# Hybrid S5 and convolution mixer, attention, and retrieved-expert layers

A Trainium2 kernel in raw Bass, and a series of changes to it. Each change is traced through the code, then its result is given.

In `hybrid_mixer`, PE projects the normalised input in `NZ` = 12 tiles, and Vector and Pool build the rotation tables `ec` and `es` by doubling. A loop over `NST` = 16 state tiles then has PE form input products in `bank[0]` to `bank[3]`, Vector rotate them in `rot` and scan them into `st`, Pool and Vector multiply `st` by the tables into `pr`, and PE project `pr` into `bank[4]` and `bank[5]`. `st` and `pr` have two slots, chosen by `k % 2`. Between state tiles PE accumulates a 31-tap convolution in `bank[6]` and `bank[7]` from `vpad` and a ring of eight `diag` slots that Scalar fills, both kept as a high and a low part. Counting semaphores order all of this, within an engine as well as between engines.

## The inputs

The reference program's inputs, by name, type and shape:

~~~text
x: float32 [1, 512, 1024]
norm_mix: float32 [2, 1024]
norm_ffn: float32 [2, 1024]
norm_final: float32 [1024]
mix_w_in: float32 [1, 1024, 1536]
s5_lambda_re: float32 [1, 32, 64]
s5_lambda_im: float32 [1, 32, 64]
s5_log_step: float32 [1, 32]
s5_b_re: float32 [1, 32, 64, 16]
s5_b_im: float32 [1, 32, 64, 16]
s5_c_re: float32 [1, 32, 16, 64]
s5_c_im: float32 [1, 32, 16, 64]
s5_d: float32 [1, 32, 16]
s5_w_glu: float32 [1, 512, 512]
conv_dw_w: float32 [1, 31, 512]
conv_dw_b: float32 [1, 512]
conv_ln_g: float32 [1, 512]
conv_ln_b: float32 [1, 512]
mix_w_out: float32 [1, 1024, 1024]
attn_w_qkv: float32 [1, 1024, 1280]
attn_b_qkv: float32 [1, 1280]
attn_sinks: float32 [1, 16]
attn_w_o: float32 [1, 1024, 1024]
peer_w_q: float32 [2, 1024, 2048]
peer_sub_keys: float32 [2, 8, 2, 128, 128]
peer_u: float32 [2, 16384, 1024]
peer_v: float32 [2, 16384, 1024]
~~~

## The kernel

This version passes the check below. Parts that the changes do not touch are left out, as marked.

~~~python
import concourse.bass as bass
from concourse import mybir
from concourse.alu_op_type import AluOpType
from contextlib import ExitStack
import math
import numpy as np
P = 128
F32 = mybir.dt.float32
I32 = mybir.dt.int32
U32 = mybir.dt.uint32
F32R = mybir.dt.float32r
ALU = AluOpType
ACT = mybir.ActivationFunctionType
AX_X = mybir.AxisListType.X
SEQ, DM = 512, 1024
NB = SEQ // P
KD = DM // P
EPS = 1e-6
S5_W, S5_G, S5_H, S5_P = 512, 32, 16, 64
NST = S5_G * S5_P // P
UT = S5_W // P
CONV_K = 31
NH, NKV, HD, ROT = 16, 2, 64, 8
QKV = (NH + 2 * NKV) * HD
NEG = -1.0e30
PH, PK, TOPK = 8, 128, 16
NEXP = PK * PK
NQT = 2 * PH
class Chain:
    def __init__(self, eng, sem):
        self.eng, self.sem, self.n = eng, sem, 0
    def link(self, ins):
        self.n += 1
        ins.then_inc(self.sem, 1)
        self.eng.wait_ge(self.sem, self.n)
class Sems:
    def __init__(self, nc, ctx, tag):
        self.nc, self.ctx, self.tag, self.made = nc, ctx, tag, []
    def __call__(self, name):
        s = self.nc.alloc_semaphore(self.tag + name)
        self.made.append(s)
        return s
    def block(self):
        self.ctx.callback(self.clear)
        return self.ctx.enter_context(self.nc.Block())
    def clear(self):
        self.nc.clear_and_free_semaphores(self.made)
        self.nc.all_engine_barrier()
def bc(ap, shape):
    return ap.broadcast_to(shape)
class Norm:
    def __init__(self, sem, tag, x, h, hT, stat, g, tp, ident):
        self.x, self.h, self.hT, self.stat, self.g, self.tp, self.ident = x, h, hT, stat, g, tp, ident
        self.squares, self.mean_ready = sem(tag + "_squares"), sem(tag + "_mean_ready")
# ... lines 55 to 83 left out
    def act_take(self, act, b):
        for n in (2 * b, 2 * b + 1):
            act.wait_ge(self.turned, n + 1)
            half = n % 2
            act.copy(self.hT[:, 4 * half:4 * half + 4, b * P:(b + 1) * P], self.tp[half]).then_inc(self.hT_ready, 1)
# ... lines 89 to 94 left out
def hybrid_mixer(nc, D, x, h, hT, low, stat, ident, loaded, iota):
    with ExitStack() as ctx:
        def sb(name, shape, dt=F32):
            return ctx.enter_context(nc.sbuf_tensor(name, shape, dt))
# ... lines 99 to 101 left out
        PAD = CONV_K - 1
# ... lines 103 to 107 left out
        g = gsg[:, :, :].rearrange("p a t -> p (a t)")
        ec = sb("m0_ec", [P, NST, SEQ])
        w_out = ec[:, :, :].rearrange("p (k two) t -> p k (two t)", two=2)
        es = sb("m0_es", [P, NST, SEQ])
        work = sb("m0_work", [P, 16, SEQ])
        tmp_c = work[:, 0:4, :].rearrange("p a t -> p (a t)")
        tmp_s = work[:, 4:8, :].rearrange("p a t -> p (a t)")
        rot = work[:, 0:4, :]
        st = work[:, 4:8, :].rearrange("p (b r) t -> p b r t", b=2)
        pr = work[:, 8:16, :].rearrange("p (b r) t -> p b r t", b=2)
        diag = [sb("m0_diag", [P, 8, P], F32R), diag_lo]
        bT = sb("m0_bT", [P, 2, UT, P])
        cT = sb("m0_cT", [P, 2, NST, 32])
        cc = sb("m0_cc", [P, 3, NST, 32])
        sp = sb("m0_sp", [P, 3, NST])
        pv = sb("m0_pv", [P, 40, NST])
        pw = sb("m0_pw", [P, 2, 9, NST])
        dcol = sb("m0_dcol", [P, 4, UT])
        cw = sb("m0_cw", [P, UT, CONV_K])
        cw_hi, cw_lo = sb("m0_cw_hi", [P, UT, CONV_K], F32R), sb("m0_cw_lo", [P, UT, CONV_K])
        ones = sb("m0_ones", [P, P])
        bank = [ctx.enter_context(nc.psum_tensor(f"m0_ps{i}", [P, SEQ], F32)) for i in range(8)]
# ... lines 130 to 140 left out
        s_coef = sem("c_scaled")
        s_z = sem("z_tile_done")
        s_zact, s_zdve = sem("z_tile_taken_by_act"), sem("z_tile_taken_by_dve")
        s_sg, s_pad = sem("gate_sigmoid_ready"), sem("pad_zeroed")
        s_v = sem("input_products_ready")
        s_vused = sem("input_products_taken")
        s_state = sem("states_scanned")
        s_pd, s_pp = sem("products_by_dve"), sem("products_by_pool")
        s_h = sem("states_rotated")
        s_vlo, s_cw = sem("conv_input_split"), sem("taps_split")
        s_cmm = sem("state_tile_projected")
        s_yd, s_yg = sem("y_with_skip_ready"), sem("y_gelu_ready")
        s_diag = sem("tap_diagonal_ready")
        s_tap = sem("tap_done")
        s_cv = sem("conv_tile_taken")
        s_ones = sem("ones_ready")
        s_mean, s_cen, s_sq = sem("mean_ready"), sem("centred_ready"), sem("centred_squared")
# ... lines 158 to 164 left out
        N = Norm(sem, "n", x, h, hT, stat, g, tp, ident[:, :])
        tp2 = [bank[i][:, :].rearrange("p (a b) -> p a b", a=4) for i in range(2)]
        N2 = Norm(sem, "n2", x, h, hT, stat, g, tp2, ident[:, :])
        NZ = 12
        zcol = [0, 1, 2, 3] + [c for i in range(UT) for c in (8 + i, 4 + i)]
# ... lines 170 to 172 left out
        def skip(dve, c):
            dve.wait_ge(s_cmm, 4 * (c + 1))
            dve.scalar_tensor_tensor(yg[:, c, :], uT[:, c, :], dcol[:, 0, c:c + 1], bank[4 + c % 2][:, :],
                                     ALU.mult, ALU.add).then_inc(s_yd, 1)
        @block.sync
        def _(sp_):
            for b in range(NB):
                sp_.dma_start(x[:, b, :], D["x"][b * P:(b + 1) * P, :]).then_inc(s_x[b], 16)
            sp_.dma_start(ident[:, :], D["ident"]).then_inc(loaded, 16)
            sp_.dma_start(g, D["g_mix"][0:1, :].to_broadcast([P, DM])).then_inc(N.g_loaded, 16)
            for dst, src in ((sp[:, :, :], D["s5_scal"]), (bT[:, :, :, :], D["s5_bT"]), (cT[:, :, :, :], D["s5_cT"]),
                             (dcol[:, :, :], D["chan_cols"]), (cw[:, :, :], D["conv_w"])):
                sp_.dma_start(dst, src).then_inc(s_par, 16)
            for n in range(NZ + 2):
                if n >= 4:
                    sp_.wait_ge(s_wuse, n - 3)
                slot = wring[:, n % 4, :]
                if n < NZ:
                    dst, src = slot.rearrange("p (k c) -> p k c", k=KD), win[zcol[n]]
                else:
                    dst, src = slot.rearrange("p (k c) -> p k c", k=2), wglu[:, 2 * (n - NZ):2 * (n - NZ) + 2, :]
                sp_.dma_start(dst, src).then_inc(s_win[n % 4], 16)
            sp_.wait_ge(s_h, 2 * NST)
            sp_.dma_start(w_out, D["w_out"].rearrange("(k p) c -> p k c", p=P)).then_inc(s_wout, 16)
            sp_.wait_ge(s_sout, UT)
            sp_.dma_start(g, D["g_ffn"][0:1, :].to_broadcast([P, DM])).then_inc(N2.g_loaded, 16)
        @block.gpsimd
        def _(pool):
            pool.memset(ones[:, :], 1.0 / S5_W).then_inc(s_ones, 1)
            pool.iota(iota[:, :], pattern=[[1, TOPK]], base=0, channel_multiplier=0,
                      allow_small_or_imprecise_dtypes=True).then_inc(s_iota, 1)
            pool.wait_ge(s_iota, 1)
            pool.wait_ge(s_par, 80)
            pool.tensor_copy(cw_hi[:, :, :], cw[:, :, :]).then_inc(s_cw, 1)
            pool.wait_ge(s_cw, 1)
            pool.tensor_tensor(cw_lo[:, :, :], cw[:, :, :], cw_hi[:, :, :], ALU.subtract).then_inc(s_cw, 1)
            pool.wait_ge(s_cw, 2)
            ch = Chain(pool, s_poolc)
            pool.wait_ge(s_pow, 1)
            pool.wait_ge(s_first, 2)
            for j in range(9):
                n = 1 << j
                for a, m in ([(0, n)] if n <= 128 else [(o, 128) for o in range(0, n, 128)]):
                    t = tmp_s[:, 0:NST * m].rearrange("p (k t) -> p k t", k=NST)
                    pc = bc(pw[:, 0, j, :].unsqueeze(2), [P, NST, m])
                    ps = bc(pw[:, 1, j, :].unsqueeze(2), [P, NST, m])
                    pool.wait_ge(s_ec, j)
                    pool.wait_ge(s_es, j)
                    pool.tensor_tensor(es[:, :, n + a:n + a + m], es[:, :, a:a + m], pc, ALU.mult).then_inc(s_poolc, 1)
                    pool.tensor_tensor(t, ec[:, :, a:a + m], ps, ALU.mult).then_inc(s_poolc, 1)
                    ch.n += 2
                    pool.wait_ge(s_poolc, ch.n)
                    ch.link(pool.tensor_tensor(es[:, :, n + a:n + a + m], es[:, :, n + a:n + a + m], t, ALU.add))
                pool.sem_inc(s_es, 1)
            for k in range(NST):
                if k >= 2:
                    pool.wait_ge(s_cmm, k - 1)
                pool.wait_ge(s_state, 2 * k + 1)
                pool.tensor_tensor(pr[:, k % 2, 1, :], st[:, k % 2, 0, :], es[:, k, :], ALU.mult).then_inc(s_pp, 1)
                pool.wait_ge(s_state, 2 * k + 2)
                pool.tensor_tensor(pr[:, k % 2, 3, :], st[:, k % 2, 1, :], es[:, k, :], ALU.mult).then_inc(s_pp, 1)
                pool.tensor_tensor(pr[:, k % 2, 2, :], st[:, k % 2, 1, :], ec[:, k, :], ALU.mult).then_inc(s_pp, 1)
                pool.wait_ge(s_pd, k + 1)
                pool.wait_ge(s_pp, 3 * (k + 1))
                for o, a, op in ((0, 3, ALU.subtract), (2, 1, ALU.add)):
                    pool.tensor_tensor(pr[:, k % 2, o, :], pr[:, k % 2, o, :], pr[:, k % 2, a, :], op).then_inc(s_h, 1)
        @block.scalar
        def _(act):
            for b in range(NB):
                N.act_sums(act, b, s_x[b], 16)
                if b:
                    N.act_take(act, b - 1)
            N.act_take(act, NB - 1)
            act.wait_ge(s_sin_in, 1)
            act.activation(pv[:, 20, :], pv[:, 15, :], ACT.Sin).then_inc(s_sin, 1)
            act.activation(pv[:, 21, :], pv[:, 15, :], ACT.Sin, scale=0.5).then_inc(s_sin, 1)
            for n in range(UT):
                act.wait_ge(s_z, n + 1)
                act.copy(uT[:, n, :], bank[n % 4][:, :]).then_inc(s_zact, 1)
            for i in range(UT):
                act.wait_ge(s_z, 4 + 2 * i + 1)
                if i >= 2:
                    act.wait_ge(s_zdve, i - 1)
                act.activation(gsg[:, i % 2, :], bank[(4 + 2 * i) % 4][:, :], ACT.Sigmoid).then_inc(s_zact, 1)
            act.wait_ge(s_z, NZ)
            for part in range(2):
                act.activation(vpad[part][:, :, 0:PAD], bc(ident[:, 0:PAD].unsqueeze(1), [P, UT, PAD]), ACT.Copy,
                               scale=0.0).then_inc(s_pad, 1)
            def take_conv(i):
                act.wait_ge(s_tap, CONV_K * (i + 1))
                act.activation(cv[:, i, :], bank[6 + i % 2][:, :], ACT.Identity, bias=dcol[:, 1, i:i + 1]).then_inc(s_cv, 1)
            def gelu(i):
                act.wait_ge(s_yd, i + 1)
                act.activation(yg[:, i, :], yg[:, i, :], ACT.Gelu).then_inc(s_yg, 1)
            act.wait_ge(s_cw, 2)
            for q in range(UT * CONV_K):
                if q >= 8:
                    act.wait_ge(s_tap, q - 7)
                for part, c in ((0, cw_hi), (1, cw_lo)):
                    act.activation(diag[part][:, q % 8, :], ident[:, :], ACT.Copy,
                                   scale=c[:, q // CONV_K, q % CONV_K:q % CONV_K + 1].bitcast(F32)).then_inc(s_diag, 1)
                if q >= CONV_K and q % CONV_K == 3:
                    take_conv(q // CONV_K - 1)
                if q in (74, 102):
                    gelu((74, 102).index(q))
            take_conv(UT - 1)
            gelu(2)
            gelu(3)
            for i in range(UT):
                act.wait_ge(s_cen, i + 1)
                act.activation(rot[:, i, :], cv[:, i, :], ACT.Square).then_inc(s_sq, 1)
            for i in range(UT):
                act.wait_ge(s_glu, i + 1)
                if i >= 2:
                    act.wait_ge(s_sout, i - 1)
                act.activation(gsg[:, i % 2, :], bank[i % 4][:, :], ACT.Sigmoid).then_inc(s_gs, 1)
            act.wait_ge(s_vr, 1)
            act.activation(st[:, 0, 0, :], st[:, 0, 1, :], ACT.Sqrt).then_inc(s_sd, 1)
            for i in range(UT):
                act.wait_ge(s_yn, i + 1)
                act.activation(hT[:, 4 + i, :], cv[:, i, :], ACT.Silu, bias=dcol[:, 3, i:i + 1],
                               scale=dcol[:, 2, i:i + 1]).then_inc(s_lnout, 1)
            N2.act_all(act, s_xr, [2, 4, 6, 8])
        @block.vector
        def _(dve):
            ch = Chain(dve, s_chain)
            def V(i):
                return pv[:, i, :]
            def ts(o, a, s1, s2, op0, op1=ALU.bypass):
                ch.link(dve.tensor_scalar(o, a, s1, s2, op0, op1))
            def tt(o, a, b, op):
                ch.link(dve.tensor_tensor(o, a, b, op))
            def stt(o, a, s, b, op0, op1):
                ch.link(dve.scalar_tensor_tensor(o, a, s, b, op0, op1))
            MAGIC = 12582912.0
            def exp_small(o, a, n, r, t):
                ts(t, a, -87.0, 88.0, ALU.max, ALU.min)
                ts(n, t, 1.0 / math.log(2.0), MAGIC, ALU.mult, ALU.add)
                ts(n, n, MAGIC, None, ALU.subtract)
                stt(r, n, -0.693359375, t, ALU.mult, ALU.add)
                stt(r, n, 2.12194440e-4, r, ALU.mult, ALU.add)
# ... lines 314 to 327 left out
            ts(V(10), V(9), 1.0 / (2 * math.pi), MAGIC, ALU.mult, ALU.add)
            ts(V(11), V(10), MAGIC, None, ALU.subtract)
            c1 = 6.28125
            c2 = float(np.float32(2 * math.pi - c1))
# ... lines 332 to 334 left out
            stt(V(14), V(11), -c3, V(13), ALU.mult, ALU.add)
            dve.tensor_scalar(V(15), V(14), 3.1415925, -3.1415925, ALU.min, ALU.max).then_inc(s_sin_in, 1)
            dve.wait_ge(s_sin, 2)
            stt(V(22), V(21), -2.0, V(21), ALU.mult, ALU.mult)
            ts(pw[:, 0, 0, :], V(22), 1.0, None, ALU.add)
            ts(pw[:, 1, 0, :], V(20), 1.0, None, ALU.mult)
            for j in range(8):
                tt(V(23), pw[:, 0, j, :], pw[:, 0, j, :], ALU.mult)
                tt(V(24), pw[:, 1, j, :], pw[:, 1, j, :], ALU.mult)
                tt(pw[:, 0, j + 1, :], V(23), V(24), ALU.subtract)
                stt(pw[:, 1, j + 1, :], pw[:, 0, j, :], 2.0, pw[:, 1, j, :], ALU.mult, ALU.mult)
            dve.memset(ec[:, :, 0:1], 1.0).then_inc(s_first, 1)
            dve.memset(es[:, :, 0:1], 0.0).then_inc(s_first, 1)
            dve.sem_inc(s_pow, 1)
            dve.wait_ge(s_first, 2)
            for j in range(9):
                n = 1 << j
                for a, m in ([(0, n)] if n <= 128 else [(o, 128) for o in range(0, n, 128)]):
                    t = tmp_c[:, 0:NST * m].rearrange("p (k t) -> p k t", k=NST)
                    pc = bc(pw[:, 0, j, :].unsqueeze(2), [P, NST, m])
                    ps = bc(pw[:, 1, j, :].unsqueeze(2), [P, NST, m])
                    dve.wait_ge(s_es, j)
                    dve.tensor_tensor(ec[:, :, n + a:n + a + m], ec[:, :, a:a + m], pc, ALU.mult).then_inc(s_chain, 1)
                    dve.tensor_tensor(t, es[:, :, a:a + m], ps, ALU.mult).then_inc(s_chain, 1)
                    ch.n += 2
                    dve.wait_ge(s_chain, ch.n)
                    tt(ec[:, :, n + a:n + a + m], ec[:, :, n + a:n + a + m], t, ALU.subtract)
                dve.sem_inc(s_ec, 1)
            ts(V(25), V(5), -1.0, None, ALU.add)
# ... lines 364 to 375 left out
            tt(V(34), V(27), lim, ALU.mult)
            tt(V(35), V(33), V(34), ALU.subtract)
            tt(V(37), V(35), V(32), ALU.mult)
            kr = bc(V(36).unsqueeze(2), [P, NST, 32])
            ki = bc(V(37).unsqueeze(2), [P, NST, 32])
            tt(cc[:, 1, :, :], cT[:, 1, :, :], ki, ALU.mult)
            tt(cc[:, 2, :, :], cT[:, 0, :, :], kr, ALU.mult)
            tt(cc[:, 0, :, :], cc[:, 2, :, :], cc[:, 1, :, :], ALU.subtract)
            tt(cc[:, 1, :, :], cT[:, 0, :, :], ki, ALU.mult)
            tt(cc[:, 2, :, :], cT[:, 1, :, :], kr, ALU.mult)
            stt(cc[:, 2, :, :], cc[:, 2, :, :], -1.0, cc[:, 1, :, :], ALU.mult, ALU.subtract)
            dve.sem_inc(s_coef, 1)
            for i in range(UT):
                dve.wait_ge(s_zact, UT + i + 1)
                dve.wait_ge(s_z, 4 + 2 * i + 2)
                dve.tensor_tensor(cv[:, i, :], bank[(5 + 2 * i) % 4][:, :], gsg[:, i % 2, :], ALU.mult)\
                   .then_inc(s_zdve, 1)
                dve.wait_ge(s_zdve, i + 1)
                dve.tensor_copy(vpad[0][:, i, PAD:], cv[:, i, :]).then_inc(s_vlo, 1)
            dve.wait_ge(s_vlo, UT)
            for i in range(UT):
                dve.tensor_tensor(vpad[1][:, i, PAD:], cv[:, i, :], vpad[0][:, i, PAD:], ALU.subtract)\
                   .then_inc(s_vlo, 1)
            dve.wait_ge(s_es, 9)
            for k in range(NST):
                mag = bc(pv[:, 5, k:k + 1], [P, SEQ])
                vre, vim = bank[2 * (k % 2)], bank[2 * (k % 2) + 1]
                dve.wait_ge(s_v, k + 1)
                dve.tensor_tensor(rot[:, 0, :], vre[:, :], ec[:, k, :], ALU.mult).then_inc(s_chain, 1)
                dve.tensor_tensor(rot[:, 1, :], vim[:, :], es[:, k, :], ALU.mult).then_inc(s_chain, 1)
                if k:
                    dve.wait_ge(s_state, 2 * k)
                dve.tensor_tensor(rot[:, 2, :], vim[:, :], ec[:, k, :], ALU.mult).then_inc(s_chain, 1)
                dve.tensor_tensor(rot[:, 3, :], vre[:, :], es[:, k, :], ALU.mult).then_inc(s_chain, 1)
                dve.wait_ge(s_chain, ch.n + 2)
                dve.tensor_tensor(rot[:, 0, :], rot[:, 0, :], rot[:, 1, :], ALU.add).then_inc(s_chain, 1)
                dve.wait_ge(s_chain, ch.n + 4)
                dve.tensor_tensor(rot[:, 2, :], rot[:, 2, :], rot[:, 3, :], ALU.subtract).then_inc(s_chain, 1)
                dve.sem_inc(s_vused, 1)
                dve.wait_ge(s_chain, ch.n + 5)
                if k >= 2:
                    dve.wait_ge(s_pp, 3 * (k - 1))
                dve.tensor_tensor_scan(st[:, k % 2, 0, :], mag, rot[:, 0, :], 0.0, ALU.mult, ALU.add).then_inc(s_state, 1)
                dve.wait_ge(s_chain, ch.n + 6)
                dve.tensor_tensor_scan(st[:, k % 2, 1, :], mag, rot[:, 2, :], 0.0, ALU.mult, ALU.add).then_inc(s_state, 1)
                ch.n += 6
                if k >= 2:
                    dve.wait_ge(s_cmm, k - 1)
                dve.wait_ge(s_state, 2 * k + 1)
                dve.tensor_tensor(pr[:, k % 2, 0, :], st[:, k % 2, 0, :], ec[:, k, :], ALU.mult).then_inc(s_pd, 1)
                if k % 4 == 2 and k > 2:
                    skip(dve, k // 4 - 1)
            skip(dve, UT - 1)
            dve.wait_ge(s_mean, 1)
            for i in range(UT):
                dve.tensor_tensor(cv[:, i, :], cv[:, i, :], bank[6][:, :], ALU.subtract).then_inc(s_cen, 1)
            for i in range(UT):
                dve.wait_ge(s_gs, i + 1)
                dve.tensor_tensor(hT[:, i, :], yg[:, i, :], gsg[:, i % 2, :], ALU.mult).then_inc(s_sout, 1)
            dve.wait_ge(s_var, 1)
            dve.tensor_scalar(st[:, 0, 1, :], bank[7][:, :], EPS, None, ALU.add).then_inc(s_vr, 1)
            dve.wait_ge(s_sd, 1)
            dve.reciprocal(st[:, 1, 0, :], st[:, 0, 0, :]).then_inc(s_rs, 1)
            dve.wait_ge(s_rs, 1)
            for i in range(UT):
                dve.tensor_tensor(cv[:, i, :], cv[:, i, :], st[:, 1, 0, :], ALU.mult).then_inc(s_yn, 1)
            for n in range(2 * NB):
                dve.wait_ge(s_o, n + 1)
# ... lines 444 to 449 left out
        def _(pe):
# ... lines 451 to 453 left out
            pe.wait_ge(N.hT_ready, 2 * NB)
            for n in range(NZ):
                pe.wait_ge(s_win[n % 4], 16 * (n // 4 + 1))
                if n >= 4:
# ... lines 458 to 465 left out
                for k in range(KD):
                    mm = pe.matmul(bank[n % 4][:, :], w[:, k, :], hT[:, k, :], start=(k == 0), stop=(k == KD - 1))
                mm.then_inc(s_z, 1)
                pe.wait_ge(s_z, n + 1)
                pe.sem_inc(s_wuse, 1)
            def inputs(k):
                if k == 0:
                    pe.wait_ge(s_zact, 2 * UT)
                    pe.wait_ge(s_zdve, UT)
                if k >= 2:
                    pe.wait_ge(s_vused, k - 1)
                c, r = k // 4, 32 * (k % 4)
                for part in range(2):
                    mm = pe.matmul(bank[2 * (k % 2) + part][:, :], bT[r:r + 32, part, c, :], uT[r:r + 32, c, :],
                                   start=True, stop=True, tile_position=(r, 0))
                mm.then_inc(s_v, 1)
            def outputs(k):
                c, r = k // 4, 32 * (k % 4)
                if k == 0:
                    pe.wait_ge(s_coef, 1)
                if k % 4 == 0 and c >= 2:
                    pe.wait_ge(s_yd, c - 1)
                pe.wait_ge(s_h, 2 * (k + 1))
                for part in range(2):
                    mm = pe.matmul(bank[4 + c % 2][r:r + 32, :], cc[:, 2 * part, k, :], pr[:, k % 2, 2 * part, :],
                                   start=(part == 0), stop=(part == 1), tile_position=(0, r))
                mm.then_inc(s_cmm, 1)
            def conv_taps(taps, upto):
                while taps < min(upto, UT * CONV_K):
                    i, j = taps // CONV_K, taps % CONV_K
                    if j == 0 and i >= 2:
                        pe.wait_ge(s_cv, i - 1)
                    if j == 0:
                        pe.wait_ge(s_vlo, UT + i + 1)
                    pe.wait_ge(s_diag, 2 * (taps + 1))
                    for w, v in ((0, 0), (1, 0), (0, 1)):
                        mm = pe.matmul(bank[6 + i % 2][:, :], diag[w][:, taps % 8, :], vpad[v][:, i, j:j + SEQ],
                                       start=(j == 0 and (w, v) == (0, 0)), stop=(j == CONV_K - 1 and v == 1))
                    mm.then_inc(s_tap, 1)
                    taps += 1
                return taps
            pe.wait_ge(s_par, 80)
            pe.wait_ge(s_pad, 2)
            inputs(0)
            taps = 0
            for k in range(NST):
                if k + 1 < NST:
                    inputs(k + 1)
                taps = conv_taps(taps, 8 * (k + 1))
                if k:
                    outputs(k - 1)
            outputs(NST - 1)
            pe.wait_ge(s_ones, 1)
            pe.wait_ge(s_cv, UT)
            for i in range(UT):
                mm = pe.matmul(bank[6][:, :], ones[:, :], cv[:, i, :], start=(i == 0), stop=(i == UT - 1))
            mm.then_inc(s_mean, 1)
            pe.wait_ge(s_yg, UT)
            for q in range(2):
                pe.wait_ge(s_win[(NZ + q) % 4], 16 * ((NZ + q) // 4 + 1))
            for i in range(UT):
                for k in range(UT):
                    w = wring[:, (NZ + k // 2) % 4, :].rearrange("p (k c) -> p k c", k=2)[:, k % 2, i * P:(i + 1) * P]
                    mm = pe.matmul(bank[i][:, :], w, yg[:, k, :], start=(k == 0), stop=(k == UT - 1))
                mm.then_inc(s_glu, 1)
# ... lines 531 to 560 left out
def peer(nc, D, layer, x, h, hT, stat, ident, iota, g_next, out=None):
    tag = f"p{layer}_"
    R = 8
    with ExitStack() as ctx:
        def sb(name, shape, dt=F32):
            return ctx.enter_context(nc.sbuf_tensor(tag + name, shape, dt))
        def two(name, shape, dt=F32):
            return [sb(f"{name}{p}", shape, dt) for p in range(2)]
        sem = Sems(nc, ctx, tag)
        g = sb("g", [P, DM])
        wq, keys = two("wq", [P, KD, P]), two("keys", [P, PK])
        qT = two("qT", [P, SEQ])
        S = sb("S", [P, NB, 2, PK])
        urow, vrow = sb("urow", [P, R, DM]), sb("vrow", [P, R, DM])
        diag = two("diag", [P, TOPK, P])
        sc2 = sb("sc2", [P, 2, PK])
        tops, topi = sb("tops", [P, 2, TOPK]), sb("topi", [P, 2, TOPK], U32)
# ... lines 578 to 586 left out
        bankA = ctx.enter_context(nc.psum_tensor(tag + "psA", [P, SEQ], F32))
        bankB = ctx.enter_context(nc.psum_tensor(tag + "psB", [P, SEQ], F32))
        hp = ctx.enter_context(nc.psum_tensor(tag + "hp", [P, DM], F32))
        acc = [ctx.enter_context(nc.psum_tensor(f"{tag}acc{p}", [P, DM], F32)) for p in range(2)]
# ... lines 591 to 598 left out
        s_vg = [sem(f"v_rows{i}_landed") for i in range(R)]
        s_h = sem("h_staged")
        s_idu, s_idv = sem("u_indices_ready"), sem("v_indices_ready")
        s_best, s_exp = sem("best_scores_ready"), sem("exponents_ready")
# ... lines 603 to 610 left out
        N = Norm(sem, "n", x, h, hT, stat, g[:, :], tp, ident[:, :])
        PIECES = (slice(0, P), slice(P, SEQ))
# ... lines 613 to 616 left out
        def held(eng, name, s, value):
            eng.wait_ge(s, value)
            eng.sem_inc(s_tick[name], 1)
        block = sem.block()
        @block.sync
        def _(sp):
            def load(n, c, row):
                sp.dma_start(wq[c][:, :, :].rearrange("p k c -> p (k c)"), wq_d[row, :]).then_inc(s_wq[c], 16)
                sp.dma_start(keys[c][:, :], keys_d[row, :]).then_inc(s_keys[c], 16)
            for c in range(2):
                load(c, c, slice(c * P, (c + 1) * P))
            sp.dma_start(g[:, :], g_next.to_broadcast([P, DM])).then_inc(N.g_loaded, 16)
            with sp.Fori(0, PH - 1) as hd:
                for c in range(2):
                    sp.wait_ge(s_wqfree, 2 * hd + c + 1)
                    load(None, c, bass.ds((2 * hd + 2 + c) * P, P))
            if out is not None:
                for b in range(NB):
                    sp.wait_ge(N.h_ready, b + 1)
                    sp.dma_start(out[b * P:(b + 1) * P, :], h[:, b, :]).then_inc(s_out, 16)
                sp.wait_ge(s_out, 16 * NB)
        @block.gpsimd
        def _(pool):
            def rows(p, k, slots, free, landed, ids, table, value):
                held(pool, "pool", free, value)
                pool.indirect_dma_start(slots[:, k % R, :], None, table,
                                        bass.IndirectOffsetOnAxis(ap=ids[p][:, k:k + 1], axis=0))\
                    .then_inc(landed[k % R], 16)
            def step(v, b, more):
                p = b % 2
                if more:
                    held(pool, "pool", s_idu, v + 2)
                held(pool, "pool", s_idv, v + 1)
                for k in range(TOPK):
                    if more:
                        rows(1 - p, k, urow, s_ufree, s_ug, idu, utab, 16 * v + 16 + k + 1)
                    rows(p, k, vrow, s_vfree, s_vg, idv, vtab, 16 * v + k + 1)
            pool.wait_ge(s_idu, 1)
            for k in range(TOPK):
                rows(0, k, urow, s_ufree, s_ug, idu, utab, k + 1)
            with pool.Fori(0, PH - 1) as hd:
                for b in range(NB):
                    step(4 * hd + b, b, True)
            for b in range(NB):
                step(4 * (PH - 1) + b, b, b < NB - 1)
        @block.scalar
        def _(act):
            def stage_h(v, b):
                held(act, "act", s_ufree, 16 * v + R)
                act.copy(hp[:, :], h[:, b, :]).then_inc(s_h, 1)
            def exponents(v, p):
                held(act, "act", s_best, v + 1)
                act.activation(e[p][:, :], best[p][:, :], ACT.Exp, bias=negm[p][:, 0:1],
                               accum_out=esum[p][:, 0:1]).then_inc(s_exp, 1)
            def take_queries(t, c):
                held(act, "act", s_q, t + 1)
                act.copy(qT[c][:, :], bankA[:, :]).then_inc(s_qT, 1)
            def weights(v, p):
                held(act, "act", s_ufree, 16 * v + 16 + R)
                act.activation(ga[p][:, :], a[p][:, :], ACT.Gelu).then_inc(s_gelu, 1)
                held(act, "act", s_dgfree, v + 1)
                held(act, "act", s_w, v + 1)
                for k in range(TOPK):
                    act.activation(diag[p][:, k, :], ident[:, :], ACT.Copy, scale=w[p][:, k:k + 1]).then_inc(s_dg, 1)
            def step(hd, b, last):
                v, p = 4 * hd + b, b % 2
                if not (last and b == NB - 1):
                    stage_h(v + 1, (b + 1) % NB)
                if not (last and b >= NB - 2):
                    exponents(v + 2, p)
                if b < 2 and not last:
                    take_queries(2 * hd + 2 + b, b)
                if not (last and b == NB - 1):
                    weights(v + 1, 1 - p)
            for n, cols in enumerate(PIECES):
                for c in range(2):
                    act.wait_ge(s_q0, 2 * n + c + 1)
                    act.copy(qT[c][:, cols], acc[0][:, c * SEQ:(c + 1) * SEQ][:, cols]).then_inc(s_qT0, 1)
            stage_h(0, 0)
            exponents(0, 0)
            exponents(1, 1)
            weights(0, 0)
            with act.Fori(0, PH - 1) as hd:
                for b in range(NB):
                    step(hd, b, False)
            for b in range(NB):
                step(PH - 1, b, True)
                N.act_sums(act, b, s_xb, b + 1)
                if b and out is None:
                    N.act_take(act, b - 1)
            if out is None:
                N.act_take(act, NB - 1)
# ... lines 709 to 711 left out
            def both(f):
                for c in range(2):
                    f(c).then_inc(s_chain, 1)
                ch.n += 2
                dve.wait_ge(s_chain, ch.n)
            def take_scores(head):
                held(dve, "dve", s_sd, 2 * head + 2)
                for c, bank in enumerate((bankB, bankA)):
                    dve.tensor_copy(S[:, :, c, :], bank[:, :].rearrange("p (b k) -> p b k", b=NB)).then_inc(s_S, 1)
                held(dve, "dve", s_S, 2 * head + 2)
# ... lines 722 to 752 left out
            def v_indices(p):
                ch.link(dve.tensor_copy(idv[p][:, :], idu[p][:, :]))
                dve.sem_inc(s_idv, 1)
# ... lines 756 to 823 left out
            def release(head, c):
                pe.wait_ge(s_sd, 2 * head + c + 1)
                pe.sem_inc(s_wqfree, 1)
# ... lines 827 to 882 left out
def attention_mixer(nc, D, x, h, hT, stat, ident):
    QUADS = NB * NH // 4
    SLOT = (0, 2, 1, 3)
    with ExitStack() as ctx:
        def sb(name, shape, dt=F32):
            return ctx.enter_context(nc.sbuf_tensor("at_" + name, shape, dt))
# ... lines 889 to 905 left out
        bank = [ctx.enter_context(nc.psum_tensor(f"at_ps{i}", [P, 2, 512], F32)) for i in range(4)]
        def B(i):
            return bank[i // 2][:, i % 2, :]
# ... lines 909 to 921 left out
        N = Norm(sem, "n", x, h, hT, stat, g[:, :], tp, ident[:, :])
        PIECES = [(0, 512), (512, 512), (1024, 256)]
        BESIDE = {0: ("qkv", 6), 1: ("qkv", 7), 2: ("qkv", 8), 4: ("qkv", 9), 5: ("qkv", 10), 6: ("qkv", 11),
                  7: ("out", 0), 8: ("out", 1), 9: ("out", 2), 10: ("out", 3), 13: ("out", 4), 14: ("out", 5)}
        AHEAD = 2 * len(PIECES)
        def piece_bank(m):
            return B(m % 4 if m < AHEAD else 7)
        def out_bank(o):
            return B(6 if o == 2 * NB - 1 else 7)
        block = sem.block()
        @block.sync
        def _(sp):
            w_d = D["w_qkv"].rearrange("(k p) c -> p k c", p=P)
            for q, (c0, cn) in enumerate(PIECES):
                for k in (0, KD // 2):
                    sp.dma_start(wqkv[:, k:k + KD // 2, c0:c0 + cn], w_d[:, k:k + KD // 2, c0:c0 + cn])\
                      .then_inc(s_w[2 * q + 2 * k // KD], 16)
            sp.dma_start(bias[:, :], D["b_qkv"].to_broadcast([P, QKV])).then_inc(s_c, 16)
            sp.dma_start(cs[:, :, :, :], D["rope"]).then_inc(s_c, 16)
            sp.dma_start(sinks[:, :], D["sinks"].to_broadcast([P, NH])).then_inc(s_c, 16)
            sp.dma_start(mask[:, :, :], D["masks"]).then_inc(s_c, 16)
            sp.dma_start(wo[:, :, :], D["w_o"].rearrange("(k p) c -> p k c", p=P)).then_inc(s_wo, 16)
            sp.dma_start(g[:, :], D["g_ffn"][1:2, :].to_broadcast([P, DM])).then_inc(N.g_loaded, 16)
        @block.gpsimd
        def _(pool):
            pool.memset(kT[:, :, 0:P], 0.0).then_inc(s_pad, 1)
            pool.memset(v[:, 0, :], 0.0).then_inc(s_pad, 1)
        @block.scalar
        def _(act):
            def take_qk(b):
                for q in range(2):
                    act.wait_ge(s_tq, 3 * b + q + 1)
                    act.copy(qT[:, b, 4 * q:4 * q + 4, :].rearrange("p a t -> p (a t)"), B(4 + q)).then_inc(s_tqt, 1)
                act.wait_ge(s_tq, 3 * b + 3)
                act.copy(kT[:, :, P + b * P:P + (b + 1) * P],
                         B(7)[:, 0:2 * P].rearrange("p (g t) -> p g t", g=2)).then_inc(s_tqt, 1)
            def exps(n):
                act.wait_ge(s_nm, n + 1)
                if n >= 2:
                    act.wait_ge(s_tpd, n - 1)
                for j in range(4):
                    act.activation(pe_[:, n % 2, j, :], sc[:, n % 2, j, :], ACT.Exp, bias=sm[:, n % 2, 2, j:j + 1],
                                   accum_out=sm[:, n % 2, 5, j:j + 1]).then_inc(s_e, 1)
                act.activation(sm[:, n % 2, 4, :], sm[:, n % 2, 3, :], ACT.Exp).then_inc(s_e, 1)
            def take_turned(n):
                act.wait_ge(s_tpd, n + 1)
                if n >= 2:
                    act.wait_ge(s_pv, n - 1)
                act.copy(pT[:, n % 2, :, :].rearrange("p (a c) t -> p a (c t)", a=2), bank[2][:, :, :]).then_inc(s_tpt, 1)
            def take_outputs(n):
                act.wait_ge(s_pv, n + 1)
                b, quad = n // 4, n % 4
                act.copy(hT[:, 2 * quad:2 * quad + 2, b * P:(b + 1) * P],
                         B(6)[:, 0:2 * P].rearrange("p (m t) -> p m t", m=2)).then_inc(s_pvt, 1)
            take_qk(0)
            exps(0)
            for n in range(QUADS):
                if n + 1 < QUADS:
                    exps(n + 1)
                take_turned(n)
                if n:
                    take_outputs(n - 1)
                if n % 4 == 1 and n // 4 + 1 < NB:
                    take_qk(n // 4 + 1)
                kind, o = BESIDE.get(n - 1, ("", 0))
                if kind == "out" and o % 2 == 1:
                    N.act_sums(act, o // 2, s_xr, o + 1)
            take_outputs(QUADS - 1)
            for b in range(NB - 1):
                N.act_take(act, b)
            N.act_sums(act, NB - 1, s_xr, 2 * NB)
            N.act_take(act, NB - 1)
        @block.vector
        def _(dve):
            ch = Chain(dve, s_chain)
            dve.wait_ge(s_c, 64)
            def take_piece(m):
# ... lines 999 to 1002 left out
                if q < 2:
                    dve.tensor_tensor(qk[:, b, 8 * q:8 * q + 8, :].rearrange("p n d -> p (n d)"), ps,
                                      bias[:, c0:c0 + cn], ALU.add).then_inc(s_pt, 1)
                else:
                    dve.tensor_tensor(qk[:, b, NH:, :].rearrange("p n d -> p (n d)"), ps[:, 0:P],
                                      bias[:, c0:c0 + P], ALU.add).then_inc(s_chain, 1)
                    ch.n += 1
                    dve.tensor_tensor(v[:, b + 1, :], ps[:, P:2 * P], bias[:, c0 + P:c0 + 2 * P],
                                      ALU.add).then_inc(s_pt, 1)
                    rotate(b)
            def rotate(b):
# ... lines 1014 to 1021 left out
                dve.wait_ge(s_chain, ch.n)
                dve.tensor_tensor(x1, rt[:, 0, :, :], rt[:, 1, :, :], ALU.subtract).then_inc(s_chain, 1)
                dve.tensor_tensor(x2, rt[:, 2, :, :], rt[:, 3, :, :], ALU.add).then_inc(s_chain, 1)
                ch.n += 2
                dve.wait_ge(s_chain, ch.n)
                dve.tensor_copy(kd[:, b, :, :, :], bc(qk[:, b, NH:, :].unsqueeze(2), [P, NKV, 2, HD])).then_inc(s_rope, 1)
            def add_out(o):
                dve.wait_ge(s_o, o + 1)
# ... lines 1030 to 1049 left out
            def back(n):
# ... lines 1051 to 1054 left out
                dve.tensor_tensor(pe_[:, n % 2, :, :], pe_[:, n % 2, :, :],
                                  bc(c[:, 7, :].unsqueeze(2), [P, 4, 2 * P]), ALU.mult).then_inc(s_pn, 1)
            for m in range(AHEAD):
                take_piece(m)
# ... lines 1059 to 1071 left out
        def _(pe):
# ... lines 1073 to 1136 left out
            def outputs(n):
                b, quad = n // 4, n % 4
                pe.wait_ge(s_tpt, n + 1)
                if n:
                    pe.wait_ge(s_pvt, n)
                for j in range(4):
                    hq = 4 * quad + j
                    r, grp = 64 * (hq % 2), hq // (NH // NKV)
                    for side in range(2):
                        mm = pe.matmul(B(6)[r:r + 64, (j // 2) * P:(j // 2 + 1) * P],
                                       v[:, b + side, grp * HD:(grp + 1) * HD], pT[:, n % 2, 2 * SLOT[j] + side, :],
                                       start=(side == 0), stop=(side == 1), tile_position=(0, r))
                mm.then_inc(s_pv, 1)
            pe.wait_ge(s_pad, 2)
            for m in range(AHEAD):
                project(m)
# ... lines 1153 to 1156 left out
            for n in range(QUADS):
# ... lines 1158 to 1165 left out
                if kind:
                    bank7_free(n)
                    if n < 2 or n % 4 == 1:
                        pe.wait_ge(s_tqt, 3 * min(n // 4 + 1 + (n % 4 == 1), NB))
                if kind == "qkv":
                    project(i)
# ... lines 1172 to 1181 left out
def build(nc, D, out):
    with ExitStack() as ctx:
        x = ctx.enter_context(nc.sbuf_tensor("x_res", [P, NB, DM], F32))
        ident = ctx.enter_context(nc.sbuf_tensor("ident", [P, P], F32))
        loaded = ctx.enter_context(nc.semaphore("ident_loaded"))
        iota = ctx.enter_context(nc.sbuf_tensor("iota16", [P, TOPK], F32))
        stat = ctx.enter_context(nc.sbuf_tensor("norm_stat", [P, 4, NB], F32))
        h = ctx.enter_context(nc.sbuf_tensor("h", [P, NB, DM], F32))
        with nc.sbuf_tensor("m0_vpad_lo", [P, UT, CONV_K - 1 + SEQ], F32R) as vpad_lo, \
                nc.sbuf_tensor("m0_diag_lo", [P, 8, P], F32R) as diag_lo:
            low = (vpad_lo, diag_lo)
        hT = ctx.enter_context(nc.sbuf_tensor("hT", [P, KD, SEQ], F32))
# ... lines 1194 to 1197 left out
def kernel(**inputs):
# ... lines 1199 to 1202 left out
    def tiles(v, n):
        return v.reshape(n, P).T
# ... lines 1205 to 1228 left out
    D = {"w_qkv": a["attn_w_qkv"][0], "b_qkv": a["attn_b_qkv"], "sinks": a["attn_sinks"].reshape(NH // 4, 2, 2).transpose(0, 2, 1).reshape(1, NH), "w_o": a["attn_w_o"][0],
# ... lines 1230 to 1236 left out
    for name, v in D.items():
        v = np.ascontiguousarray(v)
        arrays[f"in_{name}"] = v
        aps[name] = nc.dram_tensor(f"in_{name}", v.shape, mybir.dt.from_np(v.dtype), kind="ExternalInput").ap()
    out = nc.dram_tensor("out", (SEQ, DM), F32, kind="ExternalOutput").ap()
# ... lines 1242 to 1245 left out
~~~

## The check

Each version is built for the chip and then run in the instruction-level simulator with its race detector on. The run must end, and the outputs must be finite and agree with the reference within bounds. A version can fail by a data race (a PSUM bank conflict among them), a semaphore race, a deadlock, NaN or inf, wrong values, a read of memory that it has not written, or a refusal by the build. The simulator fills memory that was never written with NaN and refuses most reads of bytes that still belong to an earlier tile.

## Change 1, to the kernel above

This one passes the check and is taken as given; a later change starts from it.

~~~diff
--- before.py
+++ after.py
@@ -396,6 +396,11 @@
             for i in range(UT):
                 dve.tensor_tensor(vpad[1][:, i, PAD:], cv[:, i, :], vpad[0][:, i, PAD:], ALU.subtract)\
                    .then_inc(s_vlo, 1)
+            def states(k):
+                dve.wait_ge(s_pd, 2 * (k + 1))
+                dve.wait_ge(s_pp, 2 * (k + 1))
+                for o, a, op in ((0, 3, ALU.subtract), (2, 1, ALU.add)):
+                    dve.tensor_tensor(pr[:, k % 2, o, :], pr[:, k % 2, o, :], pr[:, k % 2, a, :], op).then_inc(s_h, 1)
             dve.wait_ge(s_es, 9)
             for k in range(NST):
                 mag = bc(pv[:, 5, k:k + 1], [P, SEQ])
~~~

## Change 2, on top of change 1

~~~diff
--- before.py
+++ after.py
@@ -192,7 +192,7 @@
                 else:
                     dst, src = slot.rearrange("p (k c) -> p k c", k=2), wglu[:, 2 * (n - NZ):2 * (n - NZ) + 2, :]
                 sp_.dma_start(dst, src).then_inc(s_win[n % 4], 16)
-            sp_.wait_ge(s_h, 2 * NST)
+            sp_.wait_ge(s_pd, 2 * NST)
             sp_.dma_start(w_out, D["w_out"].rearrange("(k p) c -> p k c", p=P)).then_inc(s_wout, 16)
             sp_.wait_ge(s_sout, UT)
             sp_.dma_start(g, D["g_ffn"][0:1, :].to_broadcast([P, DM])).then_inc(N2.g_loaded, 16)
@@ -225,15 +225,13 @@
                     ch.link(pool.tensor_tensor(es[:, :, n + a:n + a + m], es[:, :, n + a:n + a + m], t, ALU.add))
                 pool.sem_inc(s_es, 1)
             for k in range(NST):
+                pool.wait_ge(s_state, 2 * (k + 1))
                 if k >= 2:
                     pool.wait_ge(s_cmm, k - 1)
-                pool.wait_ge(s_state, 2 * k + 1)
                 pool.tensor_tensor(pr[:, k % 2, 1, :], st[:, k % 2, 0, :], es[:, k, :], ALU.mult).then_inc(s_pp, 1)
-                pool.wait_ge(s_state, 2 * k + 2)
                 pool.tensor_tensor(pr[:, k % 2, 3, :], st[:, k % 2, 1, :], es[:, k, :], ALU.mult).then_inc(s_pp, 1)
-                pool.tensor_tensor(pr[:, k % 2, 2, :], st[:, k % 2, 1, :], ec[:, k, :], ALU.mult).then_inc(s_pp, 1)
-                pool.wait_ge(s_pd, k + 1)
-                pool.wait_ge(s_pp, 3 * (k + 1))
+                pool.wait_ge(s_pd, 2 * (k + 1))
+                pool.wait_ge(s_pp, 2 * (k + 1))
                 for o, a, op in ((0, 3, ALU.subtract), (2, 1, ALU.add)):
                     pool.tensor_tensor(pr[:, k % 2, o, :], pr[:, k % 2, o, :], pr[:, k % 2, a, :], op).then_inc(s_h, 1)
         @block.scalar
@@ -408,8 +406,6 @@
                 dve.wait_ge(s_v, k + 1)
                 dve.tensor_tensor(rot[:, 0, :], vre[:, :], ec[:, k, :], ALU.mult).then_inc(s_chain, 1)
                 dve.tensor_tensor(rot[:, 1, :], vim[:, :], es[:, k, :], ALU.mult).then_inc(s_chain, 1)
-                if k:
-                    dve.wait_ge(s_state, 2 * k)
                 dve.tensor_tensor(rot[:, 2, :], vim[:, :], ec[:, k, :], ALU.mult).then_inc(s_chain, 1)
                 dve.tensor_tensor(rot[:, 3, :], vre[:, :], es[:, k, :], ALU.mult).then_inc(s_chain, 1)
                 dve.wait_ge(s_chain, ch.n + 2)
@@ -419,7 +415,7 @@
                 dve.sem_inc(s_vused, 1)
                 dve.wait_ge(s_chain, ch.n + 5)
                 if k >= 2:
-                    dve.wait_ge(s_pp, 3 * (k - 1))
+                    dve.wait_ge(s_pp, 2 * (k - 1))
                 dve.tensor_tensor_scan(st[:, k % 2, 0, :], mag, rot[:, 0, :], 0.0, ALU.mult, ALU.add).then_inc(s_state, 1)
                 dve.wait_ge(s_chain, ch.n + 6)
                 dve.tensor_tensor_scan(st[:, k % 2, 1, :], mag, rot[:, 2, :], 0.0, ALU.mult, ALU.add).then_inc(s_state, 1)
@@ -428,6 +424,8 @@
                     dve.wait_ge(s_cmm, k - 1)
                 dve.wait_ge(s_state, 2 * k + 1)
                 dve.tensor_tensor(pr[:, k % 2, 0, :], st[:, k % 2, 0, :], ec[:, k, :], ALU.mult).then_inc(s_pd, 1)
+                dve.wait_ge(s_state, 2 * k + 2)
+                dve.tensor_tensor(pr[:, k % 2, 2, :], st[:, k % 2, 1, :], ec[:, k, :], ALU.mult).then_inc(s_pd, 1)
                 if k % 4 == 2 and k > 2:
                     skip(dve, k // 4 - 1)
             skip(dve, UT - 1)
~~~

The change moves the `pr[:, k % 2, 2, :]` product from Pool to Vector, renumbers `s_pd` and `s_pp`, drops a Vector wait on `s_state`, and gates the `w_out` load on `s_pd`. Two things are to be checked: whether every read of `ec` is finished when `s_pd` reaches `2 * NST`, and whether the second scan has read `rot[:, 2, :]` before the next iteration overwrites it.

`w_out` is a view of all of `ec`, and `NST` is 32 * 64 / 128 = 16, so the load waits for `s_pd` at 32. Of the two tables, Pool's loop over `k` now reads only `es`. The loop's readers of `ec` are Vector's products into `rot[:, 0, :]`, `rot[:, 2, :]`, `pr[:, k % 2, 0, :]` and `pr[:, k % 2, 2, :]`. The last two raise `s_pd` twice per `k`, so 32 means that all of them are complete. The `rot` products lie behind the `s_chain` waits before the scans, and the `pr` products wait for the scans. Pool's table reads lie behind `dve.wait_ge(s_es, 9)`. Every read of `ec` is finished.

The second scan reads `rot[:, 2, :]` and raises `s_state` to `2 * k + 2`. Vector now executes `dve.wait_ge(s_state, 2 * k + 2)` before its second `pr` product, and the next iteration's write is issued after that wait. The read is over by then.

Pool raises `s_pp` twice per `k`, which matches both its wait for `2 * (k + 1)` and Vector's slot wait for `2 * (k - 1)`.

Verdict: it passes the check.

Result: the version passed the check.

## Change 3, to the kernel above

~~~diff
--- before.py
+++ after.py
@@ -403,8 +403,6 @@
                 dve.wait_ge(s_v, k + 1)
                 dve.tensor_tensor(rot[:, 0, :], vre[:, :], ec[:, k, :], ALU.mult).then_inc(s_chain, 1)
                 dve.tensor_tensor(rot[:, 1, :], vim[:, :], es[:, k, :], ALU.mult).then_inc(s_chain, 1)
-                if k:
-                    dve.wait_ge(s_state, 2 * k)
                 dve.tensor_tensor(rot[:, 2, :], vim[:, :], ec[:, k, :], ALU.mult).then_inc(s_chain, 1)
                 dve.tensor_tensor(rot[:, 3, :], vre[:, :], es[:, k, :], ALU.mult).then_inc(s_chain, 1)
                 dve.wait_ge(s_chain, ch.n + 2)
~~~

The change removes the Vector wait on `s_state` for `2 * k` that stood before the write of `rot[:, 2, :]`. Two things are to be checked: whether the previous iteration's second `tensor_tensor_scan` is ordered to finish reading `rot[:, 2, :]` before that write, and whether the remaining wait for `2 * k + 1` orders the first scan's read of `rot[:, 0, :]` before its next write.

In iteration `k - 1` the second scan reads `rot[:, 2, :]` and raises `s_state` to `2 * k`. After it, that iteration waits on `s_state` only for `2 * (k - 1) + 1`, which is the first scan's increment. Iteration `k` then waits for `s_v`, raised by `inputs(k)`; that depends on `s_vused`, which Vector raises before the scans. For `k` = 1 even that dependence is absent. With the wait gone, the product into `rot[:, 2, :]` at `k` = 1 is issued with no wait that covers the second scan of `k` = 0.

The first scan reads `rot[:, 0, :]`, and `dve.wait_ge(s_state, 2 * k + 1)` stands before the `pr` product, so the next write of `rot[:, 0, :]` comes after that read.

`rot[:, 2, :]`, a slice of `m0_work`, is therefore written while its reader is not known to be complete, which is a data race under the check. Vector's queue is strict FIFO and three instructions stand between the scan and the write, so on a chip the read may well be over by then; the rule of the race detector is what breaks.

Verdict: it fails with a data race.

Result: the version failed with a data race.

~~~text
RaceCondition: Single-core race (core 0)
WRITE(m0_work) without proper synchronization with prior op READ(m0_work) which is DVE instruction #161, but this WRITE is only synchronized with DVE instructions through #160.
Prior Instruction I-1174 : DVE TensorScalarPtr wait:S[m0_dve_chain]>=132 out=[dt.float32@m0_work_set+2560:[[8192, 128], [1, 512]]] in=[dt.float32@m0_pv_set+80:[[640, 128], [0, 512]], 0, dt.float32@m0_work_set+1024:[[8192, 128], [1, 512]]] op0=AluOpType.mult reverse0=False op1=AluOpType.add reverse1=False apply_transpose=False is_tensor_scalar_addr=False is_scalar_tensor_tensor=True is_tensor_tensor_scan=True negate_second_output=False  update:S[m0_states_scanned]++1
[cut]
~~~

## Change 4, on top of change 2

~~~diff
--- before.py
+++ after.py
@@ -224,7 +224,23 @@
                     pool.wait_ge(s_poolc, ch.n)
                     ch.link(pool.tensor_tensor(es[:, :, n + a:n + a + m], es[:, :, n + a:n + a + m], t, ALU.add))
                 pool.sem_inc(s_es, 1)
+            done = 0
+            def make_diag(upto):
+                nonlocal done
+                for q in range(done, upto):
+                    if q >= 8:
+                        pool.wait_ge(s_tap, q - 7)
+                    for part, c in ((0, cw_hi), (1, cw_lo)):
+                        pool.tensor_scalar(diag[part][:, q % 8, :], ident[:, :],
+                                           c[:, q // CONV_K, q % CONV_K:q % CONV_K + 1], 1.0,
+                                           ALU.mult, ALU.mult).then_inc(s_diag, 1)
+                done = upto
+            pool.wait_ge(s_z, NZ)
+            for part in range(2):
+                pool.tensor_scalar(vpad[part][:, :, 0:PAD], bc(ident[:, 0:PAD].unsqueeze(1), [P, UT, PAD]), 0.0, 1.0,
+                                   ALU.mult, ALU.mult).then_inc(s_pad, 1)
             for k in range(NST):
+                make_diag(min(8 * (k + 1), UT * CONV_K))
                 pool.wait_ge(s_state, 2 * (k + 1))
                 if k >= 2:
                     pool.wait_ge(s_cmm, k - 1)
@@ -394,11 +410,6 @@
             for i in range(UT):
                 dve.tensor_tensor(vpad[1][:, i, PAD:], cv[:, i, :], vpad[0][:, i, PAD:], ALU.subtract)\
                    .then_inc(s_vlo, 1)
-            def states(k):
-                dve.wait_ge(s_pd, 2 * (k + 1))
-                dve.wait_ge(s_pp, 2 * (k + 1))
-                for o, a, op in ((0, 3, ALU.subtract), (2, 1, ALU.add)):
-                    dve.tensor_tensor(pr[:, k % 2, o, :], pr[:, k % 2, o, :], pr[:, k % 2, a, :], op).then_inc(s_h, 1)
             dve.wait_ge(s_es, 9)
             for k in range(NST):
                 mag = bc(pv[:, 5, k:k + 1], [P, SEQ])
~~~

The change adds `make_diag` and the zeroing of the `vpad` pads to the Pool block, leaves the Scalar block as it is, and deletes the uncalled `states`. Two things are to be checked: whether each `diag` slot has a single ordered writer, so that `s_diag` at `2 * (taps + 1)` means both parts are ready, and whether `s_pad` at 2 means both pads are finished.

Scalar's loop over `UT * CONV_K` = 124 taps still writes `diag[part][:, q % 8, :]` and raises `s_diag` twice per tap. `make_diag` writes the same slots and raises `s_diag` just as often, giving 496 increments where PE's last wait asks for 248. Each engine waits for `s_tap` and neither waits for the other's `diag` writes, so a slot has two unordered writers and `2 * (taps + 1)` does not prove both parts. This fault is met second, because on both engines the pad writes stand ahead of the first `diag` write.

Scalar keeps `act.wait_ge(s_z, NZ)` and its two activations into `vpad[part][:, :, 0:PAD]`. Pool has `pool.wait_ge(s_z, NZ)` and two `tensor_scalar` writes to the same columns. `s_z` at 12 orders both after PE's projections but not after each other. `s_pad` gets four increments, and two writes of `vpad[0]` can supply the 2 that PE wants with `vpad[1]` unpadded. Both engines store zero, but the count no longer shows that both pads are finished.

Pool's first pad write, into `vpad[0]`, races with Scalar's.

Verdict: it fails with a data race.

Result: the version failed with a data race.

~~~text
RaceCondition: Single-core race (core 0)
WRITE(m0_vpad) without proper synchronization with prior op WRITE(m0_vpad) which is Activation instruction #27, but this WRITE is only synchronized with Activation instructions through #24.
Prior Instruction I-731 : ACT Activation wait:S[m0_z_tile_done]>=12 out=[dt.float32r@m0_vpad_set:[[2168, 128], [542, 4], [1, 30]]] in=[dt.float32@ident_set:[[128, 128], [0, 4], [1, 30]], 0, 0, 0] func=ActivationFunctionType.Copy  update:S[m0_pad_zeroed]++1
[cut]
~~~

## Change 5, on top of change 2

~~~diff
--- before.py
+++ after.py
@@ -192,7 +192,7 @@
                 else:
                     dst, src = slot.rearrange("p (k c) -> p k c", k=2), wglu[:, 2 * (n - NZ):2 * (n - NZ) + 2, :]
                 sp_.dma_start(dst, src).then_inc(s_win[n % 4], 16)
-            sp_.wait_ge(s_pd, 2 * NST)
+            sp_.wait_ge(s_h, 2 * NST)
             sp_.dma_start(w_out, D["w_out"].rearrange("(k p) c -> p k c", p=P)).then_inc(s_wout, 16)
             sp_.wait_ge(s_sout, UT)
             sp_.dma_start(g, D["g_ffn"][0:1, :].to_broadcast([P, DM])).then_inc(N2.g_loaded, 16)
@@ -224,16 +224,28 @@
                     pool.wait_ge(s_poolc, ch.n)
                     ch.link(pool.tensor_tensor(es[:, :, n + a:n + a + m], es[:, :, n + a:n + a + m], t, ALU.add))
                 pool.sem_inc(s_es, 1)
+            done = 0
+            def make_diag(upto):
+                nonlocal done
+                for q in range(done, upto):
+                    if q >= 8:
+                        pool.wait_ge(s_tap, q - 7)
+                    for part, c in ((0, cw_hi), (1, cw_lo)):
+                        pool.tensor_scalar(diag[part][:, q % 8, :], ident[:, :],
+                                           c[:, q // CONV_K, q % CONV_K:q % CONV_K + 1], 1.0,
+                                           ALU.mult, ALU.mult).then_inc(s_diag, 1)
+                done = upto
+            pool.wait_ge(s_z, NZ)
+            for part in range(2):
+                pool.tensor_scalar(vpad[part][:, :, 0:PAD], bc(ident[:, 0:PAD].unsqueeze(1), [P, UT, PAD]), 0.0, 1.0,
+                                   ALU.mult, ALU.mult).then_inc(s_pad, 1)
             for k in range(NST):
+                make_diag(min(8 * (k + 1), UT * CONV_K))
                 pool.wait_ge(s_state, 2 * (k + 1))
                 if k >= 2:
                     pool.wait_ge(s_cmm, k - 1)
                 pool.tensor_tensor(pr[:, k % 2, 1, :], st[:, k % 2, 0, :], es[:, k, :], ALU.mult).then_inc(s_pp, 1)
                 pool.tensor_tensor(pr[:, k % 2, 3, :], st[:, k % 2, 1, :], es[:, k, :], ALU.mult).then_inc(s_pp, 1)
-                pool.wait_ge(s_pd, 2 * (k + 1))
-                pool.wait_ge(s_pp, 2 * (k + 1))
-                for o, a, op in ((0, 3, ALU.subtract), (2, 1, ALU.add)):
-                    pool.tensor_tensor(pr[:, k % 2, o, :], pr[:, k % 2, o, :], pr[:, k % 2, a, :], op).then_inc(s_h, 1)
         @block.scalar
         def _(act):
             for b in range(NB):
@@ -252,30 +264,11 @@
                 if i >= 2:
                     act.wait_ge(s_zdve, i - 1)
                 act.activation(gsg[:, i % 2, :], bank[(4 + 2 * i) % 4][:, :], ACT.Sigmoid).then_inc(s_zact, 1)
-            act.wait_ge(s_z, NZ)
-            for part in range(2):
-                act.activation(vpad[part][:, :, 0:PAD], bc(ident[:, 0:PAD].unsqueeze(1), [P, UT, PAD]), ACT.Copy,
-                               scale=0.0).then_inc(s_pad, 1)
-            def take_conv(i):
+            for i in range(UT):
                 act.wait_ge(s_tap, CONV_K * (i + 1))
-                act.activation(cv[:, i, :], bank[6 + i % 2][:, :], ACT.Identity, bias=dcol[:, 1, i:i + 1]).then_inc(s_cv, 1)
-            def gelu(i):
+                act.activation(cv[:, i, :], bank[6][:, :], ACT.Identity, bias=dcol[:, 1, i:i + 1]).then_inc(s_cv, 1)
                 act.wait_ge(s_yd, i + 1)
                 act.activation(yg[:, i, :], yg[:, i, :], ACT.Gelu).then_inc(s_yg, 1)
-            act.wait_ge(s_cw, 2)
-            for q in range(UT * CONV_K):
-                if q >= 8:
-                    act.wait_ge(s_tap, q - 7)
-                for part, c in ((0, cw_hi), (1, cw_lo)):
-                    act.activation(diag[part][:, q % 8, :], ident[:, :], ACT.Copy,
-                                   scale=c[:, q // CONV_K, q % CONV_K:q % CONV_K + 1].bitcast(F32)).then_inc(s_diag, 1)
-                if q >= CONV_K and q % CONV_K == 3:
-                    take_conv(q // CONV_K - 1)
-                if q in (74, 102):
-                    gelu((74, 102).index(q))
-            take_conv(UT - 1)
-            gelu(2)
-            gelu(3)
             for i in range(UT):
                 act.wait_ge(s_cen, i + 1)
                 act.activation(rot[:, i, :], cv[:, i, :], ACT.Square).then_inc(s_sq, 1)
@@ -426,8 +419,11 @@
                 dve.tensor_tensor(pr[:, k % 2, 0, :], st[:, k % 2, 0, :], ec[:, k, :], ALU.mult).then_inc(s_pd, 1)
                 dve.wait_ge(s_state, 2 * k + 2)
                 dve.tensor_tensor(pr[:, k % 2, 2, :], st[:, k % 2, 1, :], ec[:, k, :], ALU.mult).then_inc(s_pd, 1)
-                if k % 4 == 2 and k > 2:
+                if k:
+                    states(k - 1)
+                if k % 4 == 1 and k > 1:
                     skip(dve, k // 4 - 1)
+            states(NST - 1)
             skip(dve, UT - 1)
             dve.wait_ge(s_mean, 1)
             for i in range(UT):
@@ -493,20 +489,6 @@
                     mm = pe.matmul(bank[4 + c % 2][r:r + 32, :], cc[:, 2 * part, k, :], pr[:, k % 2, 2 * part, :],
                                    start=(part == 0), stop=(part == 1), tile_position=(0, r))
                 mm.then_inc(s_cmm, 1)
-            def conv_taps(taps, upto):
-                while taps < min(upto, UT * CONV_K):
-                    i, j = taps // CONV_K, taps % CONV_K
-                    if j == 0 and i >= 2:
-                        pe.wait_ge(s_cv, i - 1)
-                    if j == 0:
-                        pe.wait_ge(s_vlo, UT + i + 1)
-                    pe.wait_ge(s_diag, 2 * (taps + 1))
-                    for w, v in ((0, 0), (1, 0), (0, 1)):
-                        mm = pe.matmul(bank[6 + i % 2][:, :], diag[w][:, taps % 8, :], vpad[v][:, i, j:j + SEQ],
-                                       start=(j == 0 and (w, v) == (0, 0)), stop=(j == CONV_K - 1 and v == 1))
-                    mm.then_inc(s_tap, 1)
-                    taps += 1
-                return taps
             pe.wait_ge(s_par, 80)
             pe.wait_ge(s_pad, 2)
             inputs(0)
@@ -514,7 +496,18 @@
             for k in range(NST):
                 if k + 1 < NST:
                     inputs(k + 1)
-                taps = conv_taps(taps, 8 * (k + 1))
+                while taps < min(8 * (k + 1), UT * CONV_K):
+                    i, j = taps // CONV_K, taps % CONV_K
+                    if j == 0 and i:
+                        pe.wait_ge(s_cv, i)
+                    if j == 0:
+                        pe.wait_ge(s_vlo, UT + i + 1)
+                    pe.wait_ge(s_diag, 2 * (taps + 1))
+                    for w, v in ((0, 0), (1, 0), (0, 1)):
+                        mm = pe.matmul(bank[6][:, :], diag[w][:, taps % 8, :], vpad[v][:, i, j:j + SEQ],
+                                       start=(j == 0 and (w, v) == (0, 0)), stop=(j == CONV_K - 1 and v == 1))
+                    mm.then_inc(s_tap, 1)
+                    taps += 1
                 if k:
                     outputs(k - 1)
             outputs(NST - 1)
~~~

The change moves the `diag` and pad writes from Scalar to Pool, moves the final `pr` combinations to Vector's `states`, accumulates all convolution tiles in `bank[6]`, and gates `w_out` on `s_h`. Two things are to be checked: whether the waits on `s_tap`, `s_cv`, `s_yd`, `s_cmm` and `s_pp` form no cycle, and whether Pool writes `diag` and `vpad` only after earlier users of those bytes finish.

In turn `k` Pool's `make_diag` needs `s_tap` up to `8 * k`, from PE's turn `k - 1`. There PE also runs `outputs(k - 2)`, which needs `states(k - 2)`; Vector runs that in turn `k - 1`, after Pool's products of turn `k - 2`. Vector's turn `k` needs `s_cmm` at `k - 1`, raised by `outputs(k - 2)`, and for `states(k - 1)` Pool's turn `k - 1`. Tiles start at taps 31, 62 and 93, in PE turns 3, 7 and 11. Of these semaphores, `s_cv` at 1 needs only `s_tap` at 31. `s_cv` at 2 needs the first Gelu, hence the `skip` in Vector's turn 5, with `s_cmm` at 4 from PE's turn 4. `s_cv` at 3 needs the `skip` in turn 9, with `s_cmm` at 8 from turn 8. Each link leads to earlier work.

`pool.wait_ge(s_tap, q - 7)` covers tap `q - 8`, the slot's last reader. `vpad_lo` and `diag_lo` are freed before `hT` is allocated, so `hT` may share their bytes; its twelve projections are finished when `s_z` reaches `NZ`. Vector writes `vpad` only from column `PAD` on, and Scalar writes neither buffer. `states(NST - 1)` waits for `s_pd` at 32 before it raises `s_h` to 32, so `w_out` is still loaded after the reads of `ec`.

Verdict: it passes the check.

Result: the version passed the check.
